# A change to a kernel

A Trainium2 kernel in raw Bass. Each change is traced through the code before it is run; then its result is given, and at the end why.

## The inputs

From the reference program:

~~~python
D_MODEL = 1024
BATCH = 1
SEQ = 256
DEPTH = 2
GROUP_WIDTH = D_MODEL // 4
HEAD_DIM = 64
N_FOX_HEADS = GROUP_WIDTH // HEAD_DIM
N_DIL_HEADS = GROUP_WIDTH // HEAD_DIM
N_DIFF_HEADS = GROUP_WIDTH // HEAD_DIM
DIFF_HALF = HEAD_DIM // 2
S5_CH = 16
S5_GROUPS = GROUP_WIDTH // S5_CH
S5_STATE = 64
BLOCK = 128
DIL_PAIRS = ((128, 1), (512, 4), (2048, 16))
REL_BUCKETS = 32
REL_MAX_EXACT = REL_BUCKETS // 2
REL_MAX_DIST = 2048
N_KEYS = 128
N_EXPERTS = N_KEYS * N_KEYS
PEER_HEADS = 8
PEER_TOPK = 16
PEER_QDIM = 256
PEER_CHUNK = 128
RMS_EPS = 1e-6
SPLIT_SIZES = [GROUP_WIDTH, GROUP_WIDTH, GROUP_WIDTH, N_FOX_HEADS,
               GROUP_WIDTH, GROUP_WIDTH, GROUP_WIDTH,
               GROUP_WIDTH, GROUP_WIDTH, GROUP_WIDTH,
               GROUP_WIDTH]
SPLIT_POINTS = [int(v) for v in np.cumsum(SPLIT_SIZES)[:-1]]
IN_WIDTH = int(sum(SPLIT_SIZES))
kernel_name = "hybrid_fox_dilated_diff_s5_peer"
~~~

The reference program's inputs, by name, type and shape:

~~~text
x: float32 [1, 256, 1024]
w_in: float32 [2, 1024, 2564]
b_forget: float32 [2, 4]
w_out: float32 [2, 1024, 1024]
norm_mix: float32 [2, 1024]
norm_ffn: float32 [2, 1024]
fox_q_norm: float32 [2, 64]
fox_k_norm: float32 [2, 64]
dil_q_norm: float32 [2, 64]
dil_k_norm: float32 [2, 64]
diff_q_norm: float32 [2, 32]
diff_k_norm: float32 [2, 32]
diff_lambda: float32 [2, 4, 32]
diff_out_norm: float32 [2, 64]
rel_bias: float32 [32, 8]
s5_a_re: float32 [2, 16, 64]
s5_a_im: float32 [2, 16, 64]
s5_log_dt: float32 [2, 16]
s5_b_re: float32 [2, 16, 64, 16]
s5_b_im: float32 [2, 16, 64, 16]
s5_c_re: float32 [2, 16, 16, 64]
s5_c_im: float32 [2, 16, 16, 64]
s5_d: float32 [2, 16, 16]
s5_glu_w: float32 [2, 256, 256]
s5_glu_b: float32 [2, 256]
peer_wq: float32 [2, 1024, 2048]
peer_keys: float32 [2, 8, 2, 128, 128]
peer_u: float32 [2, 16384, 1024]
peer_v: float32 [2, 16384, 1024]
~~~

## The kernel

This version passes the check below. Parts that the changes do not touch are left out, as marked.

~~~python
import math
from contextlib import ExitStack
import numpy as np
import concourse.bass as bass
from concourse import mybir
ALU = mybir.AluOpType
ACT = mybir.ActivationFunctionType
AX = mybir.AxisListType.X
F32 = mybir.dt.float32
U32 = mybir.dt.uint32
P = 128
D = 1024
SEQ = 256
NB = SEQ // P
DEPTH = 2
KC = D // P
GW = D // 4
HD = 64
NH = GW // HD
DH = HD // 2
S5_G, S5_C, S5_N = 16, 16, 64
NJ = S5_G * S5_N // P
BUCKETS, MAX_EXACT, MAX_DIST = 32, 16, 2048
NK = 128
NE = NK * NK
PH, TOPK = 8, 16
HP = 2 * PH
SLOTS = PH * TOPK
# ... lines 29 to 31 left out
RING = 2 * RING_G
PASSES = DEPTH * NB
# ... lines 34 to 50 left out
R_FQ, R_FK, R_DQ, R_DK = 0, 64, 128, 192
R_CQ, R_CK = 256, 288
R_CO = 320
R_BF = 384
R_LAM = 388
R_LC = 516
# ... lines 57 to 68 stand in the diff
S_CI = S_CR + GW
S_W = S_CI + GW
TWO_PI = 2.0 * math.pi
PI_A = 6.28125
PI_B = 0.0019340515136718750
PI_C = TWO_PI - PI_A - PI_B
ROUND = 12582912.0
def bc(ap, axis, n):
    dims = [list(d) for d in ap.ap]
    dims.insert(axis, [0, n])
    return bass.AP(ap.tensor, ap.offset, dims)
def rep(ap, n):
    return bass.AP(ap.tensor, ap.offset, [list(ap.ap[0]), [0, n]])
class Order:
    def __init__(self, eng, sem):
        self.eng, self.sem, self.n = eng, sem, 0
# ... lines 85 to 88 left out
    def free(self, ins):
        ins.then_inc(self.sem, 1)
        self.n += 1
    def join(self):
        self.eng.wait_ge(self.sem, self.n)
def plan_steps():
# ... lines 95 to 123 left out
    plan = []
    def do(names, n):
        for name in names:
            word = name.rsplit(" ", 1)
            if word[-1].isdigit():
# ... lines 129 to 135 stand in the diff
             ["logits 0", "softmax 0", "next rows", "turn back 1"],
             ["logits 2", "differ 0", "qk sums 2", "next mean", "scan 0"],
             ["columns 8", "weights 0", "softmax 1", "qk scale 3", "scan 1"],
             ["columns 9", "heads 0", "columns 10", "keys 1", "columns 11", "differ 1", "z 2", "qk sums 3", "turn on 0"],
# ... lines 140 to 153 stand in the diff
             ["project 0", "project 1", "project 2", "pairs 1", "ids 1"],
             ["project 3", "project 4", "project 5", "pairs 2", "ids 2"],
             ["row", "project 6", "project 7", "pairs 3", "ids 3", "z"]]
    for n in range(PASSES):
        if n == 0:
            own = [[name for name in names if name.split()[0] in ("best", "pairs", "ids")] for names in inner]
            mixing = [[name for name in names if name.split()[0] not in ("best", "pairs", "ids")] for names in inner] + middle + search
        else:
            own = tail if n + 1 < PASSES else spread
# ... lines 163 to 168 stand in the diff
                plan.append(("gathered", n - 1, 0))
            if i == 0:
                plan.append(("rows of v", n, i))
# ... lines 172 to 179 left out
def trunk(nc, x_in, w_in, w_out, row_in, gain_ffn, s5_in, glu_w, peer_wq, keys_t, table_u, table_v,
          rel_bias, const_in, bucket_in, out):
    ctx = ExitStack()
    with ctx:
        def sb(name, shape, dt=F32):
            return ctx.enter_context(nc.sbuf_tensor(name, shape, dt))
        def sem(name):
            return ctx.enter_context(nc.semaphore(name))
        ring_u = sb("ring_u", [P, RING, D])
        ring_v = sb("ring_v", [P, RING, D])
        W = sb("W", [P, 16384])
# ... lines 191 to 195 left out
        cst = sb("cst", [P, C_W])
        row = sb("row", [P, R_W])
        s5t = sb("s5t", [P, 3072])
        glu = sb("glu", [P, 2, GW])
        small = sb("small", [P, 768])
        mags = sb("mags", [P, DEPTH, NJ])
        ids = sb("ids", [P, NB, SLOTS], U32)
        gates = sb("gates", [P, NB, SLOTS])
        dots = sb("dots", [P, RING])
        acts = sb("acts", [P, RING])
        weights = sb("weights", [P, RING])
# ... lines 207 to 217 left out
        T = W[:, 0:8192]
# ... lines 219 to 222 left out
        mixed = h
        def zq_of(n):
            return h[:, n % NB, :]
        def by(ap, n):
            return ap.rearrange("p (n k) -> p n k", k=n)
        cosT, sinT = by(s5t[:, 0:1024], P), by(s5t[:, 1024:2048], P)
        bT = by(s5t[:, 2048:2560], P)
        cR, cI = s5t[:, 2560:2816], s5t[:, 2816:3072]
# ... lines 231 to 233 left out
        qm = T[:, 2048:3072]
        kT = T[:, 3072:3584].rearrange("p (i k) -> p i k", k=SEQ)
        ybuf, sbuf, gT = T[:, 3584:3840], T[:, 3840:4096], T[:, 1024:1280]
# ... lines 237 to 243 stand in the diff
        i16, pos = by(T[:, 1024:1280].bitcast(U32), TOPK), by(T[:, 1280:1408].bitcast(U32), TOPK)
        posd = T[:, 1408:1536].bitcast(U32)
        cand = by(T[:, 1536:2048], 2 * P)
        hit = T[:, 2048:2560].rearrange("p (n k a) -> p n k a", k=TOPK, a=TOPK)
        kts, z_f = by(key_rows[:, :], NK), small[:, 412:416]
        qts, sc2 = by(T[:, 4608:6656], P), by(T[:, 6656:7168], NK)
# ... lines 250 to 254 left out
        ps = ctx.enter_context(nc.psum_tensor("ps", [P, 8, 512], F32))
        lines = nc.dram_tensor("lines", [2 * NH, 512], F32, kind="Internal").ap()
        toep = nc.dram_tensor("toep", [2 * NH, P, TOEP_W], F32, kind="Internal").ap()
        s5_dram = nc.dram_tensor("s5_dram", [DEPTH - 1, P, 3072], F32, kind="Internal").ap()
        cst_in, x_load, x_load_1, line_in = sem("cst_in"), sem("x_load"), sem("x_load_1"), sem("line_in")
        bias_in, lines_out, toep_out = sem("bias_in"), sem("lines_out"), sem("toep_out")
        s5_in_done = [sem(f"s5_in_{n}") for n in range(DEPTH)]
        lines_ps, lines_copied = sem("lines_ps"), sem("lines_copied")
        s5_tabled, s5_out, out_stored = sem("s5_tabled"), sem("s5_out"), sem("out_stored")
# ... lines 264 to 268 left out
        dve_step, act_step = sem("dve_step"), sem("act_step")
        win_in = [sem(f"win_in{k}") for k in range(WIN_SLOTS)]
        first_in = [sem(f"first_in{k}") for k in range(KC)]
        wq_in = [sem(f"wq_in{k}") for k in range(2)]
        wq_early_in = [sem(f"wq_early_in{k}") for k in range(2)]
        row_load, s5_load, glu_load, ffn_load, wout_load, keys_load = (
            sem("row_load"), sem("s5_load"), sem("glu_load"), sem("ffn_load"), sem("wout_load"),
            sem("keys_load"))
        sumsq, mean_inv, rstd, h_ready = sem("sumsq"), sem("mean_inv"), sem("rstd"), sem("h_ready")
# ... lines 278 to 280 left out
        s5_exp, s5_ang, s5_sin, s5_bx, s5_bt_ps = sem("s5_exp"), sem("s5_ang"), sem("s5_sin"), sem("s5_bx"), sem("s5_bt_ps")
# ... lines 282 to 288 left out
        uT_ps, um_ready, bu_ps, bu_used = sem("uT_ps"), sem("um_ready"), sem("bu_ps"), sem("bu_used")
        s5_state, y_ps, y_ready, g_ready = sem("s5_state"), sem("y_ps"), sem("y_ready"), sem("g_ready")
# ... lines 291 to 297 stand in the diff
            return ps[:, 3, 0:256] if g == 1 else ps[:, 7, 256:512]
        plan = plan_steps()
        def walk(steps):
            for name, n, i in plan:
                if name in steps:
                    steps[name](n, i)
        line = ring_u[0:BUCKETS + 2, 7, 0:512]
# ... lines 305 to 312 stand in the diff
            return slice(i - 4, i - 3) if i >= 4 else slice(2 * i, 2 * i + 2)
        def searched(n, i):
            return {4: 1, 5: 2, 1: 3, 2: 4, 3: 5}[i] if n == 0 else 4 * n + i + 2
# ... lines 316 to 325 left out
            return n + 3 if i == 0 else i
        block = ctx.enter_context(nc.Block())
# ... lines 328 to 337 stand in the diff
                src = w_in[0, :, c0:c1].rearrange("(k p) n -> p k n", p=P)
                sp.dma_start(first_at[group][:, rows, :], src[:, rows, :]).then_inc(first_in[k], 16)
            for k in range(4):
                load_columns(0, slice(2 * k, 2 * k + 2), k)
            sp.dma_start(row[:, :], row_in[0].partition_broadcast(P)).then_inc(row_load, 16)
            for k in range(2):
                load_columns(1, slice(4 * k, 4 * k + 4), 4 + k)
            sp.dma_start(x[:, 1, :], x_rows[:, 1, :]).then_inc(x_load_1, 16)
            for k in range(2):
                load_columns(2, slice(4 * k, 4 * k + 4), 6 + k)
            sp.dma_start(s5p[1], s5_in[1]).then_inc(s5_in_done[1], 16)
            sp.dma_start(glu[:, :, :], glu_w[0].rearrange("(k p) n -> p k n", p=P)).then_inc(glu_load, 16)
            def load_chunk(n, k):
                slot = (k + 2) % WIN_SLOTS
                w = FIRST_CUTS[2] if n == 1 else IN_W
                sp.dma_start(win[:, slot, 0:w], w_in[n // NB, k * P:(k + 1) * P, 0:w]).then_inc(win_in[slot], 16)
            for n in range(PASSES):
                layer, b = n // NB, n % NB
                if n:
                    sp.wait_ge(qT_ps, 4 * n)
                    sp.wait_ge(h_ready, n)
                    for k in range(3):
                        load_chunk(n, k)
                    sp.wait_ge(sc_used, searched(n - 1, 3))
                    for k in range(3, WIN_SLOTS):
                        load_chunk(n, k)
                    if b == 0:
                        sp.wait_ge(mixed_ready, n)
                        sp.dma_start(row[:, :], row_in[layer].partition_broadcast(P)).then_inc(row_load, 16)
                        sp.wait_ge(s5_out, 16 * layer)
                        sp.wait_ge(y_ps, n)
                        sp.dma_start(s5t[:, :], s5_dram[layer - 1]).then_inc(s5_load, 16)
                        sp.dma_start(glu[:, :, :], glu_w[layer].rearrange("(k p) n -> p k n", p=P)).then_inc(glu_load, 16)
                    for k in range(WIN_SLOTS, KC):
                        sp.wait_ge(chunk_used, (KC - 1) * (n - 1) + k - WIN_SLOTS + 1)
                        load_chunk(n, k)
                sp.wait_ge(z_ps, 6 * n + 6 if n else 2)
                sp.dma_start(wout_v, w_out[layer].rearrange("(k p) n -> p k n", p=P)).then_inc(wout_load, 16)
                if n == 0:
                    sp.wait_ge(z_ps, 4)
                    sp.wait_ge(lines_out, 16)
                    for i in range(2):
# ... lines 380 to 386 stand in the diff
                    sp.dma_start(kts, keys_t[layer]).then_inc(keys_load, 16)
                sp.wait_ge(wo_ps, n + 1)
                for i in range(4):
                    if n == 0 and i < 2:
                        continue
                    if n and i >= 2:
                        sp.wait_ge(qT_ps, 4 * n + i - 1)
                    sp.dma_start(wq_at(n, i), peer_wq[layer, :, i * 512:(i + 1) * 512].rearrange("(k p) n -> p k n", p=P))\
                        .then_inc(wq_in[i % 2], 16)
                if n == 0:
                    sp.wait_ge(s5_tabled, 2)
                    sp.dma_start(s5_dram[0], tables_at[1]).then_inc(s5_out, 16)
            for b in range(NB):
                sp.wait_ge(x_done, PASSES - NB + b + 1)
                sp.dma_start(out[b * P:(b + 1) * P, :], x[:, b, :]).then_inc(out_stored, 16)
            sp.wait_ge(out_stored, 16 * NB)
        @block.scalar
        def _(a):
            step = Order(a, act_step)
            def state_steps(_, n):
                a.wait_ge(s5_in_done[n], 16)
                a.activation(small[:, 16:24], s5p[n][:, S_DT:S_DT + NJ], ACT.Exp).then_inc(s5_exp, 1)
            def phases(_, n):
                a.wait_ge(s5_ang, 2 * n + 1)
                a.activation(mags[:, n, :], small[:, 24:32], ACT.Exp).then_inc(s5_exp, 1)
            def lines_out(n, i):
                a.wait_ge(lines_ps, 1)
                a.activation(line_sb, ps[0:2 * NH, 0, :], ACT.Copy).then_inc(lines_copied, 1)
            def sines(_, n):
                sinT, cosT = by(tables_at[n][:, 1024:2048], P), by(tables_at[n][:, 0:1024], P)
                a.wait_ge(s5_ang, 2 * n + 2)
                a.activation(sinT, angs[n], ACT.Sin).then_inc(s5_sin, 1)
                a.activation(cosT, angs[n], ACT.Sin, scale=0.5).then_inc(s5_sin, 1)
            def turned(_, n):
# ... lines 421 to 423 left out
            def square(n, i):
# ... lines 425 to 437 left out
            def mean(n, i):
# ... lines 439 to 444 left out
            def next_rows(n, i):
                a.wait_ge(next_ps, 1)
                for k in range(4, KC):
                    a.activation(next_hT[:, k, :], ps[:, 1, (k - 4) * P:(k - 3) * P], ACT.Copy,
                                 scale=gain_cols(n, 0)[:, k:k + 1]).then_inc(next_act, 1)
            def next_z(n, i):
                z_out(n + 1, 2)
            def rows(n, i):
                m = 2 * n + i
                a.wait_ge(cst_in, 16)
                a.wait_ge(rows_ps, m + 1)
                for k in range(4, KC):
                    a.activation(hT[:, k, :], ps[:, 3 + 2 * i, (k - 4) * P:(k - 3) * P], ACT.Copy,
                                 scale=gain_cols(n, i)[:, k:k + 1]).then_inc(rows_act, 1)
# ... lines 459 to 462 left out
            def z_out(n, i):
# ... lines 464 to 466 left out
                for bank, dst in ((1, kv[:, :, 512:768]), (2, kv[:, :, 0:256]), (4, kv[:, :, 256:512]), (5, zq_of(n)[:, 256:512])):
                    if n == 0 and bank // 2 != i or n == 1 and (bank >= 4) != (i == 2):
                        continue
                    a.wait_ge(z_ps, z_count(n, bank))
                    src = ps[:, z_bank(n, bank), 0:BANK_CUTS[bank + 1] - BANK_CUTS[bank]]
# ... lines 472 to 478 stand in the diff
                    a.activation(u2[:, :, j, :], by(ps[:, 2, 0:256], P), ACT.Copy, scale=hm4[:, j:j + 1]).then_inc(um_ready, 1)
            def keys(n, g):
# ... lines 481 to 487 left out
                for j in range(c):
                    a.activation(q4[:, :, j, :], tq, ACT.Copy, scale=hm[:, j:j + 1]).then_inc(keys_ready, 1)
# ... lines 490 to 501 left out
            def softmax(n, g):
# ... lines 503 to 529 left out
            def gate_rows(n, i):
                a.wait_ge(gT_ps, n + 1)
                a.wait_ge(o_ps, 4 * n + 4)
                a.activation(gT, ps[:, 6, 0:256], ACT.Copy).then_inc(gT_ready, 1)
            def glu_out(n, i):
                a.wait_ge(glu_sum, n + 1)
                a.activation(sbuf, sbuf, ACT.Sigmoid).then_inc(glu_sig, 1)
            def mixed_rows(n, i):
                a.wait_ge(mT_ps, 2 * n + i + 1)
# ... lines 539 to 544 stand in the diff
                heads = heads_of(i)
                part = gates[:, n % NB, TOPK * heads.start:TOPK * heads.stop]
# ... lines 547 to 552 stand in the diff
                    a.wait_ge(rstd, norms(n, 1) + 1)
                a.wait_ge(dots_done, RING_G * (m + 1))
                if m >= 2:
                    a.wait_ge(weights_done, m - 1)
                a.activation(acts[:, g * RING_G:(g + 1) * RING_G], dots[:, g * RING_G:(g + 1) * RING_G],
                             ACT.Gelu_apprx_tanh, scale=ffn_rstd[n % NB]).then_inc(gelu_done, 1)
            def weigh(n, i):
# ... lines 560 to 565 left out
                for s in range(g * RING_G, (g + 1) * RING_G):
                    a.activation(diag[:, s, :], ident, ACT.Copy, scale=weights[:, s:s + 1]).then_inc(diag_ready, 1)
            walk({"steps": state_steps, "phases": phases, "lines": lines_out, "sines": sines, "turned": turned, "square": square, "mean": mean, "rows": rows,
# ... lines 569 to 575 stand in the diff
            v.wait_ge(cst_in, 16)
            def reduce_angle(t, k):
                step(v.tensor_scalar(k, t, 1.0 / TWO_PI, ROUND, ALU.mult, ALU.add))
                step(v.tensor_scalar(k, k, ROUND, None, ALU.subtract))
                for part in (PI_A, PI_B, PI_C):
# ... lines 581 to 595 stand in the diff
                cosT, sinT, cR, cI = by(at[:, 0:1024], P), by(at[:, 1024:2048], P), at[:, 2560:2816], at[:, 2816:3072]
                v.wait_ge(s5_sin, 2 * n + 2)
                step(v.tensor_tensor(cosT, cosT, cosT, ALU.mult))
# ... lines 599 to 622 left out
                for g in range(2):
                    step(v.tensor_scalar(bx[:, 0, :, g, :], b2, hm2[:, g:g + 1], None, ALU.mult))
                step(v.tensor_tensor(b0, bi, bc(cr, 2, S5_C), ALU.mult))
# ... lines 626 to 634 stand in the diff
                    v.tensor_copy(tables_at[0][:, 2048:2560], ps[:, 4, :]).then_inc(s5_tabled, 1)
            def mean(n, i):
                m = norms(n, i)
# ... lines 638 to 642 left out
            def rows(n, i):
# ... lines 644 to 648 left out
            def next_rows(n, i):
                v.wait_ge(next_ps, 1)
                v.tensor_tensor(next_hT[:, 0:4, :], by(ps[:, 0, :], P), bc(gain_cols(n, 0)[:, 0:4], 2, P), ALU.mult)\
                    .then_inc(next_dve, 1)
# ... lines 653 to 660 stand in the diff
                    return
                v.wait_ge(row_load, 16 * (n // NB + 1))
                lam = row[:, R_LAM:R_LAM + 128].rearrange("p (a b d) -> p a b d", a=2, b=2)
# ... lines 664 to 677 left out
            def z_out(n, i):
                b = n % NB
                v.wait_ge(rstd, norms(n, 0) + 1)
                for bank, c0, c1, dst in ((0, 0, 512, zq_of(n)[:, 512:1024]), (3, 0, GW, zq_of(n)[:, 0:GW]), (3, GW, GW + NH, z_f)):
                    if n == 0 and bank // 2 != i:
                        continue
                    v.wait_ge(z_ps, z_count(n, bank))
                    v.tensor_scalar(dst, ps[:, z_bank(n, bank), c0:c1], mix_rstd[b], None, ALU.mult).then_inc(z_dve, 1)
            def qk_sums(n, i):
# ... lines 687 to 691 left out
                if i in (0, 2):
                    v.tensor_tensor(f, z_f, row[:, R_BF:R_BF + NH], ALU.add).then_inc(f_bias, 1)
# ... lines 694 to 707 left out
            def qk_scale(n, i):
# ... lines 709 to 716 left out
                width, gains = (HD, HD, DH), (R_FQ, R_DQ, R_CQ)
                rs = small[:, 128:160].rearrange("p (a n) -> p a n", a=2)
                for k, g in (((0, 2), (1, 0)), ((2, 1),), ((0, 2),), ((1, 0),))[i]:
                    w, r0 = width[g], gains[g]
                    heads = GW // w
# ... lines 722 to 766 left out
            def softmax(n, g):
# ... lines 768 to 772 left out
            def inverse(n, g):
# ... lines 774 to 791 left out
            def heads(n, g):
# ... lines 793 to 798 left out
                else:
                    v.tensor_copy(mixed[:, b, 2 * GW + g * P:2 * GW + (g + 1) * P], o_at(g)[:, 0:P]).then_inc(o_used, 1)
            def co_sums(n, i):
                v.wait_ge(o_used, 4 * n + 2)
                co = mixed[:, n % NB, 2 * GW:3 * GW]
# ... lines 804 to 807 left out
            def co_scale(n, i):
                v.wait_ge(co_rstd, n + 1)
                co = by(mixed[:, n % NB, 2 * GW:3 * GW], HD)
                step(v.tensor_tensor(co, co, bc(small[:, 196:200], 2, HD), ALU.mult))
                v.tensor_tensor(co, co, bc(row[:, R_CO:R_CO + HD], 1, NH), ALU.mult).then_inc(co_ready, 1)
            def s5_output(n, i):
                step(v.tensor_tensor(skip, zq_of(n)[:, SU:SU + GW], row[:, R_SD:R_SD + GW], ALU.mult))
                v.wait_ge(y_ps, n + 1)
                v.tensor_tensor(ybuf, skip, ps[:, 6, 0:256], ALU.add).then_inc(y_ready, 1)
            def glu_out(n, i):
                v.wait_ge(glu_ps, n + 1)
                v.tensor_tensor(sbuf, ps[:, 6, 0:256], row[:, R_GB:R_GB + GW], ALU.add).then_inc(glu_sum, 1)
            def gated(n, i):
                v.wait_ge(glu_sig, n + 1)
                v.tensor_tensor(mixed[:, n % NB, 3 * GW:4 * GW], ybuf, sbuf, ALU.mult).then_inc(mixed_ready, 1)
            def mixed_rows(n, i):
                if i == 0:
                    v.wait_ge(mT_ps, 2 * n + 1)
                    v.tensor_copy(hT[:, 0:4, :], by(ps[:, 4, :], P)).then_inc(mT_dve, 1)
            def out_rows(n, i):
                if i == 3:
                    b = n % NB
                    v.wait_ge(wo_ps, n + 1)
# ... lines 831 to 837 stand in the diff
                    step.free(v.max(v16[:, k, 0:8], sc))
                step.join()
                for k, sc, rest in four:
                    step.free(v.max_index(i16[:, k, 0:8], v16[:, k, 0:8], sc))
# ... lines 842 to 849 left out
                k, _, rest = four[-1]
                v.max_index(i16[:, k, 8:16], v16[:, k, 8:16], rest).then_inc(sc_used, 1)
                v.wait_ge(sc_used, searched(n, i))
            def pairs(n, i):
                heads = heads_of(i)
# ... lines 855 to 873 left out
            def find_ids(n, i):
                b, heads = n % NB, heads_of(i)
                part, keys, count = slice(TOPK * heads.start, TOPK * heads.stop), slice(2 * heads.start, 2 * heads.stop), heads.stop - heads.start
# ... lines 877 to 879 left out
                v.tensor_tensor(g3, best[:, heads, :], bc(best[:, heads, 0], 2, TOPK), ALU.subtract).then_inc(best_sub, 1)
# ... lines 881 to 896 left out
                v.tensor_copy(ids[:, b, part], idf[0][:, part]).then_inc(ids_ready, 1)
                v.wait_ge(gate_exp, searched(n, i))
                step(v.reduce_sum(small[:, 400:400 + count], g3, AX))
                step(v.reciprocal(small[:, 400:400 + count], small[:, 400:400 + count]))
                v.tensor_tensor(g3, g3, bc(small[:, 400:400 + count], 2, TOPK), ALU.mult).then_inc(gates_ready, 1)
# ... lines 902 to 913 stand in the diff
                ss = slice(g * RING_G, (g + 1) * RING_G)
                v.wait_ge(gelu_done, m + 1)
                if m >= 2:
                    v.wait_ge(diag_ready, RING_G * (m - 1))
                v.tensor_tensor(weights[:, ss], acts[:, ss], gates[:, b, i * RING_G:(i + 1) * RING_G], ALU.mult)\
                    .then_inc(weights_done, 1)
            def gathered(n, i):
# ... lines 921 to 927 stand in the diff
                  "heads": heads, "co sums": co_sums, "co scale": co_scale, "s5 out": s5_output, "glu": glu_out, "gated": gated,
                  "mixed rows": mixed_rows, "out": out_rows, "best": best_scores, "pairs": pairs, "ids": find_ids,
                  "dots": take_dots, "weigh": weigh, "gathered": gathered})
        @block.tensor
        def _(pe):
            pe.wait_ge(cst_in, 16)
            pe.wait_ge(x_load, 16)
            def rows(n, i):
# ... lines 936 to 939 left out
                elif n:
                    pe.wait_ge(sc_used, searched(n - 1, 1))
                    pe.wait_ge(h_ready, n)
                    if n >= NB:
                        pe.wait_ge(x_done, n - NB + 1)
                    else:
                        pe.wait_ge(x_load_1, 16)
# ... lines 947 to 953 stand in the diff
                    mm.then_inc(gain_ps, 1)
            def turned(_, n):
# ... lines 956 to 964 left out
            def first_columns(n, i):
                group, part = i // 4, i % 4
# ... lines 967 to 974 left out
                if group == 0:
                    pe.wait_ge(first_in[part], 16)
                elif part % 2 == 0:
                    pe.wait_ge(first_in[2 + 2 * group + part // 2], 16)
# ... lines 979 to 1054 left out
            def logits(n, j):
                b, g = n % NB, j // 2
                nk = P * (b + 1)
                part = (range(4), range(4), range(2), range(2, 4))[j % 2 + 2 * (g >= 2)]
                if j % 2 == 0:
# ... lines 1060 to 1065 stand in the diff
                        pe.wait_ge(p_exp, 16 * n + 4 * g)
                elif g == 3:
                    pe.wait_ge(o_used, 4 * n + 2)
# ... lines 1069 to 1108 left out
            def heads(n, g):
# ... lines 1110 to 1145 left out
            def mixed_rows(n, i):
# ... lines 1147 to 1156 left out
            def out_rows(n, i):
# ... lines 1158 to 1162 left out
                for k in range(OUT_CUTS[i], OUT_CUTS[i + 1]):
                    for c in range(2):
                        mm = pe.matmul(ps[:, 2 + c, :], hT[:, k, :], wout_v[:, k, c * 512:(c + 1) * 512], start=(k == 0), stop=(k == KC - 1))
# ... lines 1166 to 1171 stand in the diff
                elif q >= 2:
                    pe.wait_ge(qT_ready, 4 * n + q - 1)
                if n == 0 and q < 2:
# ... lines 1175 to 1193 stand in the diff
                    if n:
                        pe.wait_ge(x_done, n)
                    else:
                        pe.wait_ge(s5_tabled, DEPTH)
                for j in range(RING_G):
                    s, k = g * RING_G + j, RING_G * i + j
                    pe.wait_ge(v_in[s], 16 * (m // 2 + 1))
                    pe.wait_ge(diag_ready, RING_G * m + j + 1)
                    for c in range(2):
                        mm = pe.matmul(ps[:, c, :], diag[:, s, :], ring_v[:, s, c * 512:(c + 1) * 512], start=(k == 0),
# ... lines 1204 to 1210 left out
        def _(gp):
            gp.wait_ge(lines_copied, 1)
            gp.dma_start(lines, line_sb).then_inc(lines_out, 16)
            gp.wait_ge(lines_out, 16)
            spread = bass.AP(lines.tensor, 0, [[512, 2 * NH], [0, P], [1, TOEP_W]])
            gp.dma_start(toep, spread).then_inc(toep_out, 16)
            gp.wait_ge(toep_out, 16)
# ... lines 1218 to 1225 stand in the diff
                    if n == 0 and i == HALVES // 8:
                        gp.wait_ge(ids_ready, searched(0, 5))
                    elif i % (HALVES // 4) == 0:
# ... lines 1229 to 1239 stand in the diff
                        gp.indirect_dma_start(ring_v[:, k % RING, :], None, table_v,
                                              bass.IndirectOffsetOnAxis(ap=ids[:, b, k:k + 1], axis=0)).then_inc(v_in[k % RING], 16)
def shape_constants(norm_mix, norm_ffn):
# ... lines 1243 to 1249 left out
    for i in range(2):
        c[:, C_HM2 + i] = p // 64 == i
    for i in range(4):
# ... lines 1253 to 1259 stand in the diff
    n = np.maximum(dist, 0)
    nf = np.maximum(n, MAX_EXACT).astype(np.float32)
# ... lines 1262 to 1281 left out
def kernel(x, w_in, b_forget, w_out, norm_mix, norm_ffn, fox_q_norm, fox_k_norm, dil_q_norm, dil_k_norm,
# ... lines 1283 to 1286 left out
    L = DEPTH
    rows = np.concatenate([np.asarray(t).reshape(L, -1) for t in (
# ... lines 1289 to 1304 left out
    s5 = np.concatenate([by_state(s5_a_re), by_state(s5_a_im), by_state(dt), by_state(s5_b_re), by_state(s5_b_im),
# ... lines 1306 to 1320 left out
~~~

## The check

Each version is built for the chip and then run in the instruction-level simulator with its race detector on. The run must end, and the outputs must be finite and agree with the reference within bounds. A version can fail by a data race, a semaphore race, a deadlock, NaN or inf, wrong values, a read of memory that it has not written, or a refusal by the build. The simulator fills memory that was never written with NaN and refuses most reads of bytes that still belong to an earlier tile.

## Change 1, to the kernel above

~~~diff
--- before.py
+++ after.py
@@ -57,12 +57,11 @@
 R_SD = 520
 R_GB = 776
 R_W = 1032
-C_ID, C_TRI, C_ONE, C_MASK = 0, 128, 256, 384
-C_TAU = 512
-C_HM2, C_HM4 = 640, 642
-C_IOTA = 646
-C_GAIN = 662
-C_W = C_GAIN + 2 * DEPTH * KC
+C_ID, C_GAIN = 0, 128
+C_REST = C_GAIN + 2 * DEPTH * KC
+C_TRI, C_ONE, C_MASK, C_TAU = C_REST, C_REST + 128, C_REST + 256, C_REST + 384
+C_HM2, C_HM4, C_IOTA = C_REST + 512, C_REST + 514, C_REST + 518
+C_W = C_REST + 534
 S_AR, S_AI, S_DT = 0, 8, 16
 S_BR, S_BI = 24, 24 + NJ * S5_C
 S_CR = S_BI + NJ * S5_C
@@ -129,7 +128,7 @@
                 plan.append((word[0], n, int(word[1])))
             else:
                 plan.append((name, n, 0))
-    first = [["lines", "steps 0", "rows 0", "square 0", "phases 0", "sines 0", "mean 0", "tables 0"],
+    first = [["steps 0", "rows 0", "lines", "square 0", "phases 0", "sines 0", "mean 0", "tables 0"],
              ["columns 0", "columns 1", "columns 2", "columns 3", "z 0"],
              ["columns 4", "s5 in", "qk sums 1", "turned 0", "row", "columns 5", "bu", "qk scale 2", "lam"],
              ["keys 0", "columns 6", "columns 7", "turn back 0", "z 1", "next square"],
@@ -140,14 +139,14 @@
              ["weights 1", "logits 4", "logits 5", "next columns 0", "next columns 1", "qk scale 1", "softmax 2", "turn on 1"],
              ["keys 2", "next columns 2", "weights 2", "heads 1", "next columns 3", "inverse 2"],
              ["heads 2", "logits 6", "co sums"],
-             ["logits 7", "y 0", "next columns 4", "softmax 3", "co scale"],
-             ["weights 3", "y 1", "next columns 5", "s5 out", "inverse 3"],
-             ["heads 3", "gate rows", "next columns 6"],
-             ["glu", "next columns 7", "mixed rows 0", "next z"]] + \
-        [["out 0", "gated", "steps 1", "phases 1", "sines 1"], ["mixed rows 1", "out 1", "out 2", "out 3", "rows 1", "square 1", "gain"],
-         ["tables 1", "query 0", "mean 1"],
-         ["score 0", "turned 1", "best 4", "pairs 4", "query 1", "score 1", "ids 4", "query 2", "score 2", "best 5", "pairs 5",
-          "query 3", "score 3"]]
+             ["logits 7", "y 0", "next columns 4", "softmax 3", "steps 1", "co scale", "phases 1", "angles 0"],
+             ["weights 3", "y 1", "next columns 5", "s5 out", "inverse 3", "angles 1"],
+             ["heads 3", "gate rows", "next columns 6", "angles 2"],
+             ["glu", "next columns 7", "angles 3", "mixed rows 0", "next z"],
+             ["out 0", "gated", "angles 4", "sines 1", "mixed rows 1", "out 1", "out 2", "tables 1", "out 3"],
+             ["rows 1", "square 1", "gain", "turned 1", "query 4", "mean 1", "score 4"],
+             ["best 4", "pairs 4", "query 5", "score 5", "query 1", "score 1", "ids 4", "query 2", "score 2", "best 5", "pairs 5",
+              "query 3", "score 3"]]
     for names in first:
         do(names, 0)
     inner = [["ids 5", "best 1"], ["rows 0", "best 2"], ["best 3"],
@@ -163,6 +162,8 @@
             mixing = mix if n + 1 < PASSES else []
         assert len(mixing) <= HALVES
         for i in range(HALVES):
+            if n == PASSES - 1 and i == 0:
+                plan.append(("h out", n, 0))
             plan.append(("dots", n, i))
             plan.append(("weigh", n, i))
             if i == 0 and n:
@@ -237,7 +238,7 @@
         s5a, s5b, s5c, s5d = [by(T[:, 4096 + 1024 * i:5120 + 1024 * i], P) for i in range(4)]
         sq = T[:, 4096:5632].rearrange("p (a n) -> p a n", a=2)
         sq_first = ring_v[:, 6, 0:512].rearrange("p (a n) -> p a n", a=2)
-        gain_f = T[0:1, 7168:8192]
+        gain_f, gain_rows = T[0:1, 7168:8192], T[:, 7168:8192]
         co_sq, skip = T[:, 7168:7424], T[:, 7424:7680]
         v16, i16f, best = by(T[:, 0:256], TOPK), by(T[:, 256:512], TOPK), by(T[:, 512:640], TOPK)
         posf, idf = T[:, 640:768], [T[:, 768:896], T[:, 896:1024]]
@@ -291,7 +292,9 @@
         gT_ps, gT_ready, glu_ps, glu_sum, glu_sig, mixed_ready = (
             sem("gT_ps"), sem("gT_ready"), sem("glu_ps"), sem("glu_sum"), sem("glu_sig"), sem("mixed_ready"))
         gain_ps, mT_ps, mT_dve, mT_act, wo_ps, x_ready = sem("gain_ps"), sem("mT_ps"), sem("mT_dve"), sem("mT_act"), sem("wo_ps"), sem("x_ready")
+        head_q_ps, head_qT, head_sc, cst_rest = sem("head_q_ps"), sem("head_qT"), sem("head_sc"), sem("cst_rest")
         qT_ps, qT_ready, sc_ps, sc_used = sem("qT_ps"), sem("qT_ready"), sem("sc_ps"), sem("sc_used")
+        h_in_ps = sem("h_in_ps")
         best_sub, gate_exp, ids_ready, gates_ready = sem("best_sub"), sem("gate_exp"), sem("ids_ready"), sem("gates_ready")
         K_BANK, Q_BANK = (2, 6, 6), (3, 5, 7)
         def o_at(g):
@@ -305,8 +308,8 @@
         line_sb = ring_u[0:2 * NH, 7, 512:1024]
         tab = ring_u[0:BUCKETS + 2, 6, 512:512 + 2 * NH]
         s5p = [T[:, 7168:7168 + S_W], ring_v[:, 7, 0:S_W]]
-        angs = [by(T[:, 1024:2048], P), by(ring_v[:, 0, :], P)]
-        turn_counts = [by(T[:, 2048:3072], P), by(ring_v[:, 1, :], P)]
+        angs = [by(T[:, 1024:2048], P), by(T[:, 2048:3072], P)]
+        turn_counts = [by(T[:, 2048:3072], P), by(ring_v[:, 6, :], P)]
         bsc = [T[:, 6144:7168], ring_v[:, 2, :]]
         tables_at = [s5t[:, :], ring_v[:, 3:6, :].rearrange("p a n -> p (a n)")]
         def heads_of(i):
@@ -328,10 +331,11 @@
         @block.sync
         def _(sp):
             x_rows = x_in.rearrange("(b p) d -> p b d", p=P)
+            sp.dma_start(cst[:, 0:C_REST], const_in[:, 0:C_REST]).then_inc(cst_in, 16)
+            sp.dma_start(x[:, 0, :], x_rows[:, 0, :]).then_inc(x_load, 16)
             sp.dma_start(line, bucket_in).then_inc(line_in, 16)
             sp.dma_start(tab, rel_bias).then_inc(line_in, 16)
-            sp.dma_start(x[:, 0, :], x_rows[:, 0, :]).then_inc(x_load, 16)
-            sp.dma_start(cst[:, :], const_in).then_inc(cst_in, 16)
+            sp.dma_start(cst[:, C_REST:C_W], const_in[:, C_REST:C_W]).then_inc(cst_rest, 16)
             sp.dma_start(s5p[0], s5_in[0]).then_inc(s5_in_done[0], 16)
             def load_columns(group, rows, k):
                 c0, c1 = FIRST_CUTS[group:group + 2]
@@ -380,7 +384,10 @@
                         sp.dma_start(wq_at(n, i), peer_wq[layer, :, i * 512:(i + 1) * 512].rearrange("(k p) n -> p k n", p=P))\
                             .then_inc(wq_early_in[i], 16)
                 sp.wait_ge(y_ready, n + 1)
-                sp.dma_start(gain_f, gain_ffn[layer:layer + 1, :]).then_inc(ffn_load, 16)
+                if n:
+                    sp.dma_start(gain_f, gain_ffn[layer:layer + 1, :]).then_inc(ffn_load, 16)
+                else:
+                    sp.dma_start(gain_rows, gain_ffn[0].partition_broadcast(P)).then_inc(ffn_load, 16)
                 if b == 0:
                     if n:
                         sp.wait_ge(sc_ps, 4 * n)
@@ -472,7 +479,9 @@
                     a.activation(dst, src if bank == 5 else by(src, 256), ACT.Copy, scale=mix_rstd[b]).then_inc(z_act, 1)
             def s5_inputs(n, i):
                 a.wait_ge(uT_ps, n + 1)
-                if n:
+                if n == 0:
+                    a.wait_ge(cst_rest, 16)
+                else:
                     a.wait_ge(ids_ready, searched(n - 1, 3))
                 u2 = T[:, 0:1024].rearrange("p (h j t) -> p h j t", h=2, j=4)
                 for j in range(4):
@@ -539,6 +548,14 @@
                 k = 4 + 2 * i
                 a.activation(hT[:, k:k + 2, :], by(ps[:, 5, i * 256:i * 256 + 256], P), ACT.Copy).then_inc(mT_act, 1)
             def query(n, i):
+                if i == 4:
+                    a.wait_ge(head_q_ps, 1)
+                    a.activation(qts[:, 0:2, :], by(ps[:, 6, 0:256], P), ACT.Copy).then_inc(head_qT, 1)
+                    return
+                if i == 5:
+                    a.wait_ge(qT_ps, 1)
+                    a.activation(qts[:, 2:4, :], by(ps[:, 6, 256:512], P), ACT.Copy).then_inc(qT_ready, 1)
+                    return
                 a.wait_ge(qT_ps, 4 * n + i + 1)
                 a.activation(qts[:, 4 * i:4 * i + 4, :], by(ps[:, 6 + i % 2, :], P), ACT.Copy).then_inc(qT_ready, 1)
             def find_ids(n, i):
@@ -547,6 +564,10 @@
                 a.wait_ge(best_sub, searched(n, i))
                 a.wait_ge(rstd, norms(n, 1) + 1)
                 a.activation(part, part, ACT.Exp, scale=ffn_rstd[n % NB]).then_inc(gate_exp, 1)
+            def h_out(n, i):
+                a.wait_ge(h_ready, n + 1)
+                a.wait_ge(qT_ready, 4 * n + 4)
+                a.activation(ps[:, 6:8, :].rearrange("p c n -> p (c n)"), h[:, n % NB, :], ACT.Copy).then_inc(h_in_ps, 1)
             def take_dots(n, i):
                 m, g = HALVES * n + i, i % 2
                 if i == 0:
@@ -569,7 +590,7 @@
                   "next square": next_square, "next mean": next_mean, "next rows": next_rows, "next z": next_z,
                   "row": layer_row, "z": z_out, "s5 in": s5_inputs, "keys": keys, "qk sums": qk_sums, "softmax": softmax,
                   "weights": head_weights, "co sums": co_sums, "s5 out": s5_output, "gate rows": gate_rows, "glu": glu_out,
-                  "mixed rows": mixed_rows, "query": query, "ids": find_ids, "dots": take_dots, "weigh": weigh})
+                  "mixed rows": mixed_rows, "query": query, "ids": find_ids, "h out": h_out, "dots": take_dots, "weigh": weigh})
         @block.vector
         def _(v):
             step = Order(v, dve_step)
@@ -581,15 +602,29 @@
                     step(v.scalar_tensor_tensor(out=t, in0=k, scalar=-part, in1=t, op0=ALU.mult, op1=ALU.add))
             def phases(_, n):
                 ar, ai = s5p[n][:, S_AR:S_AR + NJ], s5p[n][:, S_AI:S_AI + NJ]
-                th, kk, ang = small[:, 208:216], small[:, 216:224], angs[n]
+                th, kk = small[:, 208:216], small[:, 216:224]
+                v.wait_ge(cst_rest, 16)
                 v.wait_ge(s5_in_done[n], 16)
                 v.wait_ge(s5_exp, 2 * n + 1)
                 v.tensor_tensor(small[:, 24:32], small[:, 16:24], ar, ALU.mult).then_inc(s5_ang, 1)
                 step(v.tensor_tensor(th, small[:, 16:24], ai, ALU.mult))
                 reduce_angle(th, kk)
-                step(v.tensor_tensor(ang, bc(th, 2, P), bc(cst[:, C_TAU:C_TAU + P], 1, NJ), ALU.mult))
-                reduce_angle(ang, turn_counts[n])
-                v.tensor_scalar(ang, ang, 3.1415925, -3.1415925, ALU.min, ALU.max).then_inc(s5_ang, 1)
+                if n == 0:
+                    for i in range(5):
+                        turn_by(0, i)
+            def turn_by(n, i):
+                ang, counts = angs[n], turn_counts[n]
+                if i == 0:
+                    step(v.tensor_tensor(ang, bc(small[:, 208:216], 2, P), bc(cst[:, C_TAU:C_TAU + P], 1, NJ), ALU.mult))
+                    step(v.tensor_scalar(counts, ang, 1.0 / TWO_PI, ROUND, ALU.mult, ALU.add))
+                    step(v.tensor_scalar(counts, counts, ROUND, None, ALU.subtract))
+                elif i < 4:
+                    step(v.scalar_tensor_tensor(out=ang, in0=counts, scalar=-(PI_A, PI_B, PI_C)[i - 1], in1=ang,
+                                                op0=ALU.mult, op1=ALU.add))
+                else:
+                    v.tensor_scalar(ang, ang, 3.1415925, -3.1415925, ALU.min, ALU.max).then_inc(s5_ang, 1)
+            def angles(_, i):
+                turn_by(1, i)
             def tables(_, n):
                 ar, ai, mag = s5p[n][:, S_AR:S_AR + NJ], s5p[n][:, S_AI:S_AI + NJ], mags[:, n, :]
                 at = tables_at[n]
@@ -626,9 +661,9 @@
                 step(v.tensor_tensor(b1, br, bc(ci, 2, S5_C), ALU.mult))
                 step(v.tensor_tensor(b2, b0, b1, ALU.add))
                 step(v.tensor_scalar(bx[:, 1, :, 0, :], b2, hm2[:, 0:1], None, ALU.mult))
+                step.free(v.tensor_copy(cR, s5p[n][:, S_CR:S_CR + GW]))
+                step(v.tensor_scalar(cI, s5p[n][:, S_CI:S_CI + GW], -1.0, None, ALU.mult))
                 v.tensor_scalar(bx[:, 1, :, 1, :], b2, hm2[:, 1:2], None, ALU.mult).then_inc(s5_bx, 1)
-                step(v.tensor_copy(cR, s5p[n][:, S_CR:S_CR + GW]))
-                step(v.tensor_scalar(cI, s5p[n][:, S_CI:S_CI + GW], -1.0, None, ALU.mult))
             def turned(_, n):
                 if n == 0:
                     v.wait_ge(s5_bt_ps, 1)
@@ -653,8 +688,12 @@
             def gain(n, i):
                 b = n % NB
                 v.wait_ge(x_ready, n + 1)
-                v.wait_ge(gain_ps, n + 1)
-                v.tensor_tensor(h[:, b, :], x[:, b, :], ps[:, 2:4, :].rearrange("p c n -> p (c n)"), ALU.mult).then_inc(h_ready, 1)
+                if n:
+                    v.wait_ge(gain_ps, n)
+                else:
+                    v.wait_ge(ffn_load, 16)
+                gains = ps[:, 2:4, :].rearrange("p c n -> p (c n)") if n else gain_rows
+                v.tensor_tensor(h[:, b, :], x[:, b, :], gains, ALU.mult).then_inc(h_ready, 1)
                 v.wait_ge(h_ready, n + 1)
             def layer_row(n, i):
                 if n % NB:
@@ -831,7 +870,10 @@
                     v.tensor_tensor(x[:, b, :], x[:, b, :], ps[:, 2:4, :].rearrange("p c n -> p (c n)"), ALU.add).then_inc(x_ready, 1)
             def best_scores(n, i):
                 heads, q = heads_of(i), i % 4 if i < 4 else 0
-                v.wait_ge(sc_ps, 4 * n + q + 1)
+                if i == 4:
+                    v.wait_ge(head_sc, 1)
+                else:
+                    v.wait_ge(sc_ps, 4 * n + q + 1)
                 four = [(k, ps[:, 2 + q, (k - 4 * q) * NK:(k - 4 * q + 1) * NK], sc2[:, k - 4 * q, :])
                         for k in range(2 * heads.start, 2 * heads.stop)]
                 for k, sc, _ in four:
@@ -902,12 +944,17 @@
                 v.wait_ge(gates_ready, searched(n, i))
             def take_dots(n, i):
                 m, g, b = HALVES * n + i, i % 2, n % NB
+                tokens = h[:, b, :]
+                if n == PASSES - 1:
+                    tokens = ps[:, 6:8, :].rearrange("p c n -> p (c n)")
+                    if i == 0:
+                        v.wait_ge(h_in_ps, 1)
                 for j in range(RING_G):
                     s = g * RING_G + j
                     v.wait_ge(u_in[s], 16 * (m // 2 + 1))
                     if m >= 2 and j == 0:
                         v.wait_ge(gelu_done, m - 1)
-                    v.tensor_tensor_reduce(ring_u[:, s, :], ring_u[:, s, :], h[:, b, :], 1.0, 0.0, ALU.mult, ALU.add,
+                    v.tensor_tensor_reduce(ring_u[:, s, :], ring_u[:, s, :], tokens, 1.0, 0.0, ALU.mult, ALU.add,
                                            dots[:, s:s + 1]).then_inc(dots_done, 1)
             def weigh(n, i):
                 m, g, b = HALVES * n + i, i % 2, n % NB
@@ -921,7 +968,7 @@
                 b = n % NB
                 v.wait_ge(v_used, SLOTS * (n + 1))
                 v.tensor_tensor(x[:, b, :], x[:, b, :], ps[:, 0:2, :].rearrange("p c n -> p (c n)"), ALU.add).then_inc(x_done, 1)
-            walk({"phases": phases, "tables": tables, "turned": turned, "mean": mean, "rows": rows, "gain": gain,
+            walk({"phases": phases, "angles": angles, "tables": tables, "turned": turned, "mean": mean, "rows": rows, "gain": gain,
                   "next mean": next_mean, "next rows": next_rows,
                   "row": layer_row, "lam": lam_out, "z": z_out, "qk sums": qk_sums, "qk scale": qk_scale, "turn back": turn_back,
                   "scan": s5_scan, "turn on": s5_turn_on, "softmax": softmax, "inverse": inverse, "differ": differ,
@@ -947,7 +994,7 @@
                 for k in range(KC):
                     mm = pe.transpose(ps[:, 2 + 2 * i + k // 4, (k % 4) * P:(k % 4 + 1) * P], x[:, b, k * P:(k + 1) * P], ident)
                 mm.then_inc(rows_ps, 1)
-                if i:
+                if i and n:
                     pe.wait_ge(ffn_load, 16 * (n + 1))
                     for c in range(2):
                         mm = pe.matmul(ps[:, 2 + c, :], ones[0:1, :], gain_f[:, c * 512:(c + 1) * 512], start=True, stop=True)
@@ -1060,6 +1107,7 @@
                     pe.wait_ge(keys_ready, KEYS_DONE[2] * n + KEYS_DONE[max(g - 1, 0)])
                     if g == 2:
                         pe.wait_ge(f_ready, n + 1)
+                        pe.wait_ge(cst_rest, 16)
                     else:
                         pe.wait_ge(bias_in, 16 * 2 * NH)
                     if g:
@@ -1166,6 +1214,7 @@
                 if i == 3:
                     mm.then_inc(wo_ps, 1)
             def query(n, q):
+                part, q = (range(4), q) if q < 4 else (range(2 * q - 8, 2 * q - 6), 0)
                 if q == 0:
                     pe.wait_ge(rows_dve, 2 * n + 2)
                     pe.wait_ge(rows_act, 4 * (2 * n + 2))
@@ -1175,19 +1224,24 @@
                     pe.wait_ge(wq_early_in[q], 16)
                 else:
                     pe.wait_ge(wq_in[q % 2], 16 * (2 * n + q // 2))
-                for i in range(4):
+                for i in part:
                     for k in range(KC):
                         mm = pe.matmul(ps[:, 6 + q % 2, i * P:(i + 1) * P], wq_at(n, q)[:, k, i * P:(i + 1) * P], hT[:, k, :],
                                        start=(k == 0), stop=(k == KC - 1))
-                mm.then_inc(qT_ps, 1)
+                mm.then_inc(qT_ps if part[-1] == 3 else head_q_ps, 1)
             def score(n, q):
+                part, q = (range(4), q) if q < 4 else (range(2 * q - 8, 2 * q - 6), 0)
                 if q == 0:
                     pe.wait_ge(keys_load, 16 * (n // NB + 1))
-                    pe.wait_ge(h_ready, n + 1)
-                pe.wait_ge(qT_ready, 4 * n + q + 1)
-                for i in range(4):
+                    if n:
+                        pe.wait_ge(h_ready, n + 1)
+                if part[-1] == 1:
+                    pe.wait_ge(head_qT, 1)
+                else:
+                    pe.wait_ge(qT_ready, 4 * n + q + 1)
+                for i in part:
                     mm = pe.matmul(ps[:, 2 + q, i * NK:(i + 1) * NK], qts[:, 4 * q + i, :], kts[:, 4 * q + i, :], start=True, stop=True)
-                mm.then_inc(sc_ps, 1)
+                mm.then_inc(sc_ps if part[-1] == 3 else head_sc, 1)
             def add_rows(n, i):
                 m, g = HALVES * n + i, i % 2
                 if i == 0:
@@ -1218,8 +1272,6 @@
             for i in range(2 * NH):
                 skew = bass.AP(toep.tensor, i * P * TOEP_W + P - 1, [[TOEP_W - 1, P], [1, SEQ]])
                 gp.dma_start(bias[:, i, :], skew).then_inc(bias_in, 16)
-            gp.wait_ge(s5_out, 16 * (DEPTH - 1))
-            gp.wait_ge(qT_ps, 2)
             for n in range(PASSES):
                 b = n % NB
                 for i in range(HALVES):
@@ -1229,11 +1281,15 @@
                         q = i // (HALVES // 4)
                         gp.wait_ge(ids_ready, searched(n, 4 if n + q == 0 else q))
                     m = HALVES * n + i
+                    if m < 2:
+                        gp.wait_ge(qT_ps, m + 1)
                     for k in range(RING_G * i, RING_G * (i + 1)):
                         if m >= 2:
                             gp.wait_ge(dots_done, SLOTS * n + k - RING + 1)
                         gp.indirect_dma_start(ring_u[:, k % RING, :], None, table_u,
                                               bass.IndirectOffsetOnAxis(ap=ids[:, b, k:k + 1], axis=0)).then_inc(u_in[k % RING], 16)
+                    if m == 0:
+                        gp.wait_ge(s5_out, 16 * (DEPTH - 1))
                     for k in range(RING_G * i, RING_G * (i + 1)):
                         if m >= 2:
                             gp.wait_ge(v_used, SLOTS * n + k - RING + 1)
@@ -1253,7 +1309,7 @@
         c[:, C_HM4 + i] = p // 32 == i
     c[:, C_IOTA:C_IOTA + TOPK] = np.arange(TOPK)
     gains = np.stack([np.asarray(norm_mix), np.asarray(norm_ffn)], axis=1)
-    c[:, C_GAIN:C_W] = gains.reshape(2 * DEPTH * KC, P).T
+    c[:, C_GAIN:C_REST] = gains.reshape(2 * DEPTH * KC, P).T
     return c
 def bucket_constants():
     dist = 255 - np.arange(512)
~~~

### Trace

1. Hunks in order.
 - Constants are repacked: identity and gains first, the rest from `C_REST`.
 - The plan moves `lines`, spreads `angles 0..4`, moves `tables 1` and `turned 1`, and splits query/score 0 into 4 and 5.
 - `("h out", 3, 0)` is added.
 - `gain_rows` is `T[:, 7168:8192]`.
 - New semaphores: `head_q_ps`, `head_qT`, `head_sc`, `cst_rest`, `h_in_ps`.
 - `angs[1]` becomes `T[:, 2048:3072]`; `turn_counts[1]` becomes `ring_v[:, 6]`.
 - sync: two constant DMAs, and a broadcast gain load in pass 0.
 - scalar: `s5_inputs` wait, query 4/5, `h_out` into PSUM banks 6 and 7.
 - vector: `phases` split, `cR`/`cI` moved ahead of `s5_bx`, `gain` from SBUF, `best` wait, dots from PSUM.
 - tensor: no gain matmul at n=0, `cst_rest` in logits, half queries and scores.
 - gpsimd: up-front waits split by `m`.

2. Constant layout. `C_GAIN` = 128 and `C_REST` = 128 + 2*2*8 = 160. IOTA ends at 160 + 518 + 16 = 694 = `C_W`, the old width, and HM2/HM4 start at 672 and 674 without overlap. `c[:, C_GAIN:C_REST]` has 32 columns, as `gains.reshape(32, P).T` needs.

3. Who reads the late constants before `cst_rest`? Vector waits `cst_rest` in `phases` 0, ahead of `tables` (`hm2`) and everything later. Scalar waits in `s5_inputs` n=0, planned before `keys 0`; its earlier gain columns lie in the first DMA. Tensor uses `ident` early, and waits in logits for g=2. Its forget-gate work depends on `f_bias`, which Vector posts after its own wait. The left-out tensor lines could use `ones` or `tri`, but nothing printed does so earlier. No gap is shown.

4. Moving `lines` after `rows 0`: `rows 0` writes banks 2 and 3, `lines` writes bank 0. Scalar order is steps, rows, lines, which matches tensor order, so there is no cycle. The GpSimd chain starts from `lines_copied` as before.

5. Angle counts. `phases 0` posts `s5_ang` 1 and 2. `phases 1` posts 3 after `s5_exp` >= 3, given by `steps 1`; `angles 4` posts 4. Scalar `phases(1)` waits 3 and `sines(1)` waits 4. Vector order is phases 1, angles 0..4, tables 1, and `tables` waits `s5_sin` 4. Scalar reaches `sines 1` before `mixed rows 1`, and needs only `angles 4`, planned after `gated`. `gated` needs `glu_sig`, posted by Scalar earlier. No cycle.

6. Does `angs[1]` overwrite live `qm`? Both are `T[:, 2048:3072]`. `qm` is last read by `logits 7`; Vector reaches `angles 0` after `softmax 3`, whose waits are left out, and after `co scale`. Softmax consumes those logits, so the order is plausible, though its lines are not printed. Later `hit` reuses 2048:2560, but Vector passes `s5_sin` 4 in `tables 1` first, so the sines have read the angles. `turn_counts[1]` shares `ring_v[:, 6]` with `sq_first`, last used by qk sums much earlier on Vector.

7. `cR`/`cI` move: `step.free` counts the copy, the following `step` is built to wait on the count, then `bx` posts `s5_bx`. So `s5p[1]` reads and the C tables finish before the transposes and before `s5_tabled`, hence before `s5_dram` is stored and ring slot 7 is refilled.

8. `gain_rows`. The DMA follows `y_ready` 1, posted by the add that reads `skip`; `co_sq` is older still. `s5p[0]` in the same bytes was last read by `tables 0`. Vector waits `ffn_load` 16 before reading all 128 partitions. At n>=1 tensor posts `gain_ps` once per pass, so 1, 2, 3 for n = 1, 2, 3, matching `wait_ge(gain_ps, n)`. The tensor wait `16 * (n + 1)` still counts the pass-0 load.

9. `turned 1` now precedes the query's waits on `rows_dve` and `rows_act`. Which bank does it write? Its lines are left out, but `add_rows` at n=0 guards banks 0 and 1 with `s5_tabled` DEPTH, which points there and not at banks 4 and 5 of `rows 1`. It needs `s5_bx` 2, which follows `s5_sin` 4, posted by Scalar after `next z`. The earlier readers there are finished.

10. Query halves. `query 4` writes bank 6 columns 0:256 and posts `head_q_ps`; Scalar copies and posts `head_qT`; `score 4` waits it. `query 5` then writes columns 256:512, with tensor already past `head_qT`, so Scalar is not reading bank 6. `qT_ps` becomes 1 at `query 5` and 2 at `query 1`; Scalar waits agree. `query 2` on bank 6 waits `qT_ready` 1, posted by copy 5.

11. Score halves. `score 4` writes bank 2 columns 0:256 without `h_ready`; `gain` no longer reads bank 2 at n=0. The output add read it before `x_ready`, and `rows 1` transposes the updated x, so tensor must follow it. `best 4` reads columns 0:256 after `head_sc`, `best 5` the rest after `sc_ps` 1. Start flags clear bits, not data, and every score is a single matmul.

12. May `score 5` write bank 2 while `best 4` reads it? The bytes are disjoint, but the Trainium skill's PSUM page states that two engines in one bank and quadrant at once collide even at disjoint columns. `score 5` waits only `qT_ready` 1, not `sc_used`. Between `head_sc` and `score 5` tensor runs `query 5`, 2*8 matmuls of 128 columns in fp32, then Scalar's copy. `best 4` on PSUM is about six short instructions over 128 elements for two keys. By the VectorE page's 120 + FD cycles at 0.96 GHz that is about 0.26 us each, 1.6 us together. Sixteen fp32 matmuls, slower than bf16 ones, plus an isolated-latency copy, take roughly that or longer. The overlap is not ordered away, but is not certain either; this is the one open hazard.

13. GpSimd. The line `i == HALVES // 8` beside 16 slots a head fits RING_G = 4 and HALVES = 32. `m` = 0 fills ring_u 0..3 after `qT_ps` 1, `m` = 1 fills 4..7 after `qT_ps` 2, matching two early weight blocks of 4096 floats. ring_v at m=0 waits `s5_out` 16, and m=1 follows it on the queue; that wait also follows all angle and table reads.

14. `h_out`. Scalar waits `h_ready` 4 and `qT_ready` 16, both posted before pass 3 since `mixing` is empty there, then fills banks 6 and 7 (1024 fp32). Vector waits `h_in_ps` 1 before the first dot. The reduction then has one SBUF and one PSUM input, which is legal. In pass 3 adds use banks 0 and 1, so nothing else touches 6 and 7.

15. Weighing. The counts, aliases and orders that are printed close. The riskiest new access is `score 5` beside `best 4` in bank 2; the bytes are disjoint, and `query 5` with its `qT_ready` wait separates them in time. A bank conflict is the main way to fail; hidden aliases of `T` come next. The forecast is a pass, with that doubt.

Verdict before the run: it passes the check (chance of passing: 64 in 100).

### Result

The version failed with a data race.

~~~text
PsumBankConflict: PSUM bank conflict (core 0): PE WRITE(ps) and the earlier DVE READ(ps) both use PSUM bank 2, partitions 0-31, and nothing orders them: the earlier instruction is DVE instruction #213 and engine PE is only synchronized with DVE instructions through #207.
Prior Instruction I-2332 : DVE MatchReplace out=[dt.float32@W_set+6784:[[16384, 128], [1, 128]]] in=[dt.float32@W_set+16:[[16384, 128], [1, 8]], dt.float32@ps_set+1152:[[4096, 128], [1, 128]]] imm_value=-1e+30  update:S[dve_step]++1
Current Instruction I-6091 :  PE Matmult wait:S[qT_ready]>=1 out=[dt.float32@ps_set+1280:[[4096, 128], [1, 128]]] in=[dt.float32@key_rows_set+256:[[2048, 128], [1, 128]], dt.float32@W_set+4864:[[16384, 128], [1, 128]]] start_tensor_calc=True stop_tensor_calc=True tile_size=(128, 128) tile_position=(0, 0) 
~~~

## Trying a fix

Step 12 found this fault. DVE instruction #213 is the MatchReplace of `best 4` reading `ps` offset 1152; the PE Matmult of `score 5` writes offset 1280. Both lie in bank 2, and PE's `qT_ready` wait leaves it synchronized with DVE only through #207.

~~~diff
--- before.py
+++ after.py
@@ -1240,4 +1240,6 @@
                 else:
                     pe.wait_ge(qT_ready, 4 * n + q + 1)
+                if part[0] == 2:
+                    pe.wait_ge(sc_used, searched(n, 4))
                 for i in part:
                     mm = pe.matmul(ps[:, 2 + q, i * NK:(i + 1) * NK], qts[:, 4 * q + i, :], kts[:, 4 * q + i, :], start=True, stop=True)
~~~

`searched(0, 4)` is 1, posted by the closing `max_index` of `best 4`, likely behind its bank reads. `best 4` needs `head_sc`, which `score 4` posts earlier, so no cycle forms; `best 5` posts the next count only after `score 5`. `query 5` already follows the Scalar copy through `head_qT`. Hidden waits and later accesses, such as `h_out` in banks 6 and 7, remain the doubt. Chance of passing: 83 in 100.

The patched version passed the check.

The pass confirms that the wait orders `score 5` behind `best 4` without a deadlock. It does not show a chip's behavior, as the patched version was not run on one. The patch cures the fault and keeps the split. It gives up the overlap of `score 5` with `best 4`; the same wait before `query 5` would give up more.

## Why change 1 failed

The deciding rule is in the Trainium skill's page "PSUM — Partial Sum Buffer": two engines must not access one bank and 32-partition quadrant at once, disjoint columns included.

In the kernel before the change, all four score matmuls of a query finished before `sc_ps`, so none wrote bank 2 beside these reads.

On a chip, harm would come wherever the two overlap in time: that page states that collisions raise an error and spoil reads.

The trace in hindsight. Step 12 went wrong in its weighing. It found the pair and quoted the rule, then wrote "The overlap is not ordered away, but is not certain either", and step 15 forecast a pass, with a doubt, because the wait "separates them in time". Two durations were compared where an order was needed. The `qT_ready` count awaited here is posted by Scalar for a copy of bank 6, and carries nothing about the Vector reads of bank 2. The printed `score` has no `sc_used` wait before the second half, and the printed `v.max` line of `best_scores` reads `sc` in PSUM, as the first `v.max_index` does, so the conflict could be seen beforehand. The estimate also had no fp32 matmul time behind it and left out the waits between Vector steps. Step 12's "waits only `qT_ready` 1" also overlooks `keys_load`, since `q` is 0 there, but that wait orders nothing against the Vector reads of `best 4`.

Step 13 said that `i == HALVES // 8` fits RING_G = 4 and HALVES = 32. It does, but one eighth of the 128 slots is 16 for any RING_G that divides 16, provided HALVES covers all slots, so that line alone fixes neither number. It does not affect the result.

To carry over. When one PSUM bank's work is split so that a reader starts on the first half, look for a semaphore from that reader before the second half is written to the same bank. Disjoint columns or an estimate of durations do not replace it.
